# A change to a kernel

A Trainium2 kernel in raw Bass. Each change is traced through the code before it is run; then its result is given, and at the end why.

## The inputs

From the reference program:

~~~python
D_MODEL = 1024
BATCH = 1
SEQ = 512
DEPTH = 2
N_EVEN = (DEPTH + 1) // 2
N_ODD = DEPTH // 2
MEM_LEN = 256
NORM_EPS = 1e-6
MLA_HEADS = 8
MLA_NOPE = 64
MLA_ROPE = 32
MLA_QK = MLA_NOPE + MLA_ROPE
MLA_V = 64
MLA_Q_RANK = 384
MLA_KV_RANK = 256
ROPE_BASE = 10000.0
Q_BLOCK = 128
RW_HEADS = 8
RW_HEAD = 64
RW_DIM = RW_HEADS * RW_HEAD
RW_DECAY_LORA = 64
RW_AAA_LORA = 64
RW_GATE_LORA = 128
RW_LN_EPS = 64e-5
MLA_IN = MLA_Q_RANK + MLA_KV_RANK + MLA_ROPE
RW_IN = 3 * RW_DIM + RW_DECAY_LORA + RW_AAA_LORA + RW_GATE_LORA
EVEN_IN = MLA_IN + RW_IN
EVEN_MIX = MLA_HEADS * MLA_V + RW_DIM
SSM_INNER = 2 * D_MODEL
SSM_HEAD = 64
SSM_HEADS = SSM_INNER // SSM_HEAD
SSM_GROUPS = 4
SSM_STATE = 128
SSM_CONV = 4
SSM_CHUNK = 256
SSM_CONV_DIM = SSM_INNER + 2 * SSM_GROUPS * SSM_STATE
ODD_IN = SSM_INNER + SSM_CONV_DIM + SSM_HEADS
X_HEADS = 4
X_HEAD = 128
X_DIM = X_HEADS * X_HEAD
FFN_HIDDEN = -((-8 * D_MODEL) // (3 * 256)) * 256
CHUNK = 64
HEAD_DIM = 64
H_SPARSE = 8
def setup_inputs(seed=0):
    out = dict(first_inputs(seed))
    for name, value in second_inputs(seed + 1).items():
        if name != "x":
            out[name + "_2"] = value
    return out
def setup_inputs(seed=0):
    import zlib
    import numpy as np
    out = dict(_drawn_inputs(seed))
    spreads = {}
    factors = {'mla_q_norm': 6.497,
     'mla_kv_norm': 4.877,
     'mla_q_hnorm': 6.539,
     'mla_k_hnorm': 7.034,
     'rw_a0': 2.773,
     'rw_ln_b': 4.328,
     'ssm_conv_b': 2.854,
     'xa_norm_x': 6.011,
     'xa_norm_mem': 4.43,
     'xa_q_hnorm': 6.008,
     'xa_k_hnorm': 6.376,
     'mod_b_2': 4.435,
     'norm1_g_2': 7.006,
     'norm2_g_2': 5.481,
     'forget_bias_2': 2.905,
     'conv_b_2': 8.0,
     'final_g_2': 2.729}
    for name, (base, spread) in spreads.items():
        noise = np.random.default_rng([zlib.crc32(name.encode()), seed]).standard_normal(out[name].shape)
        drawn = base * np.exp(spread * noise) if base else spread * noise
        out[name] = jnp.asarray(drawn.astype(out[name].dtype))
    for name, factor in factors.items():
        out[name] = (out[name] * factor).astype(out[name].dtype)
    return out
~~~

## The kernel

This version passes the check below. Parts that the changes do not touch are left out, as marked.

~~~python
from contextlib import ExitStack
import numpy as np
import concourse.bass as bass
from concourse import mybir
F32 = mybir.dt.float32
F32R = mybir.dt.float32r
I32 = mybir.dt.int32
ALU = mybir.AluOpType
ACT = mybir.ActivationFunctionType
AX = mybir.AxisListType.X
ds = bass.ds
P = 128
S = 512
ST = S // P
# ... lines 15 to 20 left out
H_MLA, NOPE, ROPE, V_MLA = 8, 64, 32, 64
# ... lines 22 to 28 left out
INNER, GROUPS, STATE, SSM_H, CONV = 2048, 4, 128, 32, 4
XBC = INNER + 2 * GROUPS * STATE
# ... lines 31 to 41 left out
A_WORK = A_CONST + 5760
# ... lines 43 to 48 left out
    def __init__(self, W, widths, col0=0, pair=0, tokens=0, parts=None):
        self.KT = W.shape[0] // P
        self.view = W.rearrange("(t p) n -> p t n", p=P)
        self.widths, self.tokens = list(widths), tokens
        self.parts = []
        at = col0
# ... lines 55 to 70 left out
        self.eng, self.sem, self.base, self.n = eng, sem, 0, 0
# ... lines 72 to 79 left out
class K:
# ... lines 81 to 88 left out
        self.W = ctx.enter_context(nc.sbuf_tensor("work", [P, A_END - A_WORK], F32))
# ... lines 90 to 95 left out
        self.X = self.view(A_X, 8, 512)
# ... lines 97 to 100 left out
        self.at = 0
    def view(self, off, *dims):
        n = int(np.prod(dims))
        if off < A_WORK:
            assert off + n <= A_WORK, (off, dims)
            return self.shaped(self.A[:, off:off + n], dims)
        assert off + n <= A_END, (off, dims)
        return self.shaped(self.W[:, off - A_WORK:off - A_WORK + n], dims)
    def split_view(self, off, *dims):
        n = int(np.prod(dims))
        if (off, n) not in self.aliases:
            assert off + n <= (A_WORK if off < A_WORK else A_END), (off, dims)
            self.aliases[off, n] = self.nc.alloc_sbuf_tensor_at(f"split_{off}_{n}", [P, n], F32R,
                                                                offset=self.work_base + 4 * (off - A_WORK))
        return self.shaped(self.aliases[off, n][:, 0:n], dims)
# ... lines 116 to 178 left out
    def signals(self, n):
        out, self.free = self.free[:n], self.free[n:]
        return out if n > 1 else out[0]
class Stream:
# ... lines 183 to 214 left out
    def weights(self, s, half):
# ... lines 216 to 304 left out
        link = Link(dve, self.step)
# ... lines 306 to 340 left out
    flush, rate, after = None, 2, None
    def of(self, stream, job):
        self.stream, self.job = stream, job
    def signals(self, st):
        self.freed = st.signals(1)
# ... lines 346 to 364 left out
    def __init__(self, dst, after=None, flush=None, side=None, spreads=None):
        self.dst, self.after, self.flush, self.side, self.spreads = dst, after, flush, side, spreads
    def signals(self, st):
        self.freed = st.signals(1)
        if self.side:
            self.side.signals(st)
# ... lines 371 to 388 left out
    def __init__(self, T, src, hi, lo, after=None):
        self.T, self.src, self.hi, self.lo, self.after = T, src, hi, lo, after
    def signals(self, st):
        self.rounded, self.halved = st.signals(2)
# ... lines 393 to 411 left out
        self.k, self.T, self.src, self.gain, self.shift, self.turn = k, T, src, gain, shift, 0
# ... lines 413 to 420 left out
    def signals(self, st):
        (self.squared, self.summed, self.averaged, self.rooted, self.laid, self.spread, self.scaled, self.rounded,
         self.halved) = st.signals(9)
    def follow(self, norm, turn):
        self.turn = turn
# ... lines 426 to 435 left out
        self.bank = bank
# ... lines 437 to 504 left out
    def signals(self, st):
        self.rms.signals(st)
# ... lines 507 to 519 left out
        self.k, self.rms, self.gate, self.after, self.flush, self.rms_later = k, rms, gate, after, flush, rms_later
        self.ahead, self.rider = ahead, rider
    def signals(self, st):
        self.added = st.signals(1)
        if self.rms:
            self.rms.signals(st)
# ... lines 526 to 588 left out
        self.W = k.dram["mod_w_2"][l].rearrange("(t p) n -> p t n", p=P)
    def signals(self, st):
        self.first_loaded, self.second_loaded, self.first_used, self.summed, self.made, self.added = st.signals(6)
# ... lines 592 to 664 left out
class Forget:
# ... lines 666 to 672 left out
    def signals(self, st):
        self.step, self.ready, self.bent, self.summed, self.staged, self.turned, self.rounded, self.done = st.signals(8)
# ... lines 675 to 691 left out
        self.link = link = Link(dve, self.step)
# ... lines 693 to 710 left out
    def turn(self, pe, bank):
# ... lines 712 to 730 left out
    def __init__(self, k, heads, scale, work_at, hi, lo, dk, dv, key_tiles, ready, masked=False, idle_first=0):
        self.idle_first = idle_first
        self.k, self.heads, self.scale, self.hi, self.lo, self.ready = k, heads, scale, hi, lo, ready
        self.dk, self.dv, self.key_tiles, self.masked = dk, dv, key_tiles, masked
# ... lines 735 to 741 left out
        self.end = take.at
    def signals(self, st):
        (self.q_turned, self.q_ready, self.k_turned, self.k_ready, self.scored, self.peaked, self.exped, self.p_turned,
         self.p_taken, self.mixed, self.out_done, self.o_turned, self.o_rounded, self.o_ready, self.step) = st.signals(15)
# ... lines 746 to 916 left out
    def out(self, dve, link, u):
        h, t = divmod(u, ST)
        p, part = divmod(h, self.per)
        if t == 0 and part == 0 and p >= 2:
            dve.wait_ge(self.o_turned, p - 1)
        dve.wait_ge(self.mixed, u + 1)
        link.wait()
        dve.tensor_scalar(self.out_tiles[p % 2][:, t, part * self.dv:(part + 1) * self.dv],
                          self.bank(self.OB[u % 2])[:, 0:self.dv], self.inv[:, u % 8:u % 8 + 1], None,
                          ALU.mult).then_inc(self.out_done, 1)
# ... lines 927 to 930 left out
        H, link = len(self.heads), Link(dve, self.step)
# ... lines 932 to 956 left out
        self.k, self.heads, self.scale, self.hi, self.lo, self.aside = k, heads, scale, hi, lo, aside
        self.dk = self.dv = HD
        self.key_tiles, self.masked, self.per = (lambda t: t + 1), True, 2
        self.units = len(heads) * ST
        tiles = [k.split_view(at, S) for at in split_at]
        self.qs, self.kh, self.kl = tiles[0:2], tiles[2:4], tiles[4:6]
# ... lines 963 to 967 left out
    def signals(self, st):
        super().signals(st)
        self.q_rounded, self.k_rounded, self.q_staged, self.k_staged = st.signals(4)
# ... lines 971 to 1019 left out
        bank, q = self.bank(self.SB[u % 2])[:, 0:n], slice(t * P, (t + 1) * P)
# ... lines 1021 to 1059 left out
    def __init__(self, k, hid_hi, hid_lo, sg_at, rider, rider0, after=None, flush=None):
        self.k, self.hi, self.lo, self.after, self.flush = k, hid_hi, hid_lo, after, flush
        self.sg = k.view(sg_at, 4, S)
        self.rider, self.rider0 = rider, rider0
    def signals(self, st):
        self.bent, self.gated, self.made, self.rounded, self.halved = st.signals(5)
        if self.rider0 == 0:
            self.rider.signals(st)
# ... lines 1068 to 1115 left out
    def __init__(self, k, l, tile0, hid_hi, hid_lo, cv_at, sg_at, after=None, flush=None):
        self.k, self.l, self.tile0, self.hi, self.lo, self.after, self.flush = k, l, tile0, hid_hi, hid_lo, after, flush
        self.cv, self.sg = k.view(cv_at, 4, S), k.view(sg_at, 2, S)
    def signals(self, st):
        self.begun, self.tapped, self.bent, self.made, self.rounded, self.halved = st.signals(6)
# ... lines 1121 to 1179 left out
    def __init__(self, k, xbc, sg_at, after=None, flush=None, tile0=0, before=None):
        self.tile0, self.before = tile0, before
        self.k, self.xbc, self.sg, self.after, self.flush = k, xbc, k.view(sg_at, 4, S), after, flush
    def signals(self, st):
        self.begun, self.tapped, self.bent, self.made = st.signals(4)
# ... lines 1185 to 1236 left out
    def __init__(self, k, y, sg_at, norms, after=None, flush=None):
        self.k, self.y, self.sg, self.norms, self.after, self.flush = k, y, k.view(sg_at, 4, S), norms, after, flush
    def signals(self, st):
        self.bent, self.gated, self.made = st.signals(3)
        self.norms[0].signals(st)
        for turn, norm in enumerate(self.norms):
            norm.follow(self.norms[0], turn)
# ... lines 1244 to 1293 left out
    def __init__(self, G, after=None, flush=None):
        self.G, self.after, self.flush = G, after, flush
    def signals(self, st):
        self.gated = st.signals(1)
# ... lines 1298 to 1307 left out
    def __init__(self, G, first, hi, lo, after=None, flush=None):
        self.G, self.first, self.hi, self.lo, self.after, self.flush = G, first, hi, lo, after, flush
    def signals(self, st):
        self.gated, self.made, self.rounded, self.halved = st.signals(4)
# ... lines 1312 to 1352 left out
    link(dve.scalar_tensor_tensor(out=t, in0=v, scalar=-0.5, in1=r, op0=ALU.mult, op1=ALU.mult))
    link(dve.tensor_tensor(t, t, r, ALU.mult))
    link(dve.scalar_tensor_tensor(out=r, in0=t, scalar=1.5, in1=r, op0=ALU.add, op1=ALU.mult))
def norm(k, src, T, group, dst, sq, n_sq, ones, dim, eps=EPS, width=S, gain=None, shift=None, r=None, eps_op=ALU.add):
# ... lines 1357 to 1408 left out
def setup(k):
    nc, dram, PS = k.nc, k.dram, k.PS
    k.ident, k.ones = k.const(P), k.const(P)
# ... lines 1412 to 1452 left out
    k.pick, k.spread = k.const(ROW), k.const(P)
    k.mu_kept, k.ka_kept = k.const(14), k.const(RT)
    picks = k.view(at_tile(50), P)
# ... lines 1456 to 1458 left out
    at = A_WORK + n_tiles * P + ST * D
    pos_i = [k.view(at + ST * i, ST) for i in range(2)]
    freq = [k.view(at + 8, ROPE // 2), k.view(at + 8 + ROPE // 2, 8)]
    ang, turn, red = ([k.view(at + 64 + (2 * i + n) * ST * (ROPE // 2), ST * (ROPE // 2)) for n in range(2)]
                      for i in range(3))
    ROWS, N_DMA = [], 0
    with k.stage() as st:
# ... lines 1466 to 1544 left out
        def _(pe):
# ... lines 1546 to 1557 left out
            for t in range(n_tiles):
                pe.wait_ge(taken, n - 3)
                pe.transpose(PS[:, n % 4, 0:P], staging[:, t, :], k.ident).then_inc(turned, 1)
# ... lines 1561 to 1563 left out
            pe.transpose(PS[:, n % 4, 0:P], picks, k.ident).then_inc(turned, 1)
# ... lines 1565 to 1569 left out
        def _(dve):
# ... lines 1571 to 1578 left out
            dve.tensor_copy(k.pick, picks[:, 0:ROW]).then_inc(picked, 1)
            dve.wait_ge(placed, 32)
            for n, (theta, half) in enumerate(((10000.0, ROPE // 2), (500000.0, 8))):
                if n == 1:
                    for f in range(DT):
                        dve.wait_ge(turned, f + 1)
                        dve.tensor_copy(k.X[:, f, :], PS[:, f % 4, :]).then_inc(taken, 1)
# ... lines 1586 to 1651 left out
    def __init__(self, k, at=A_WORK):
        self.k, self.at = k, at
# ... lines 1654 to 1667 left out
        at, self.half = self.half + S // 2, None
        return self.k.view(at, a, b)
class MemHalves:
# ... lines 1671 to 1675 left out
    def signals(self, st):
        self.scaled, self.rounded, self.halved = st.signals(3)
    def more(self, block):
        pass
    def scalar(self, act, q, c):
        for _ in range(self.idle):
            yield
        for t in range(DT):
            act.wait_ge(self.scaled, t + 1)
            act.activation(self.hi(t), self.tmp[:, t % 3, :], ACT.Copy).then_inc(self.rounded, 1)
            yield
    def vector(self, dve, link, q, c):
        for _ in range(self.idle):
            yield
        for t in range(DT + 1):
            if t < DT:
                if t >= 3:
                    dve.wait_ge(self.halved, t - 2)
                dve.tensor_scalar(self.tmp[:, t % 3, :], self.k.memT[:, t, :], col(self.k, f"xa_norm_mem{self.l}", t), None,
                                  ALU.mult).then_inc(self.scaled, 1)
            if t >= 1:
                dve.wait_ge(self.rounded, t)
                dve.tensor_tensor(self.lo(t - 1), self.tmp[:, (t - 1) % 3, :], self.hi(t - 1),
                                  ALU.subtract).then_inc(self.halved, 1)
# ... lines 1700 to 1711 left out
    def signals(self, st):
        self.averaged, self.rooted, self.normed = st.signals(3)
# ... lines 1714 to 1734 left out
def cross_attention(k, plan, l, name, out_halves, opening, squares_at, rows_at, spare_at, halves_at, mem_at, mem_halves_at,
# ... lines 1736 to 1751 left out
    heads = [Head(q[:, :, n * X_HD:(n + 1) * X_HD], kv[:, :, n * X_HD:(n + 1) * X_HD],
                  lambda c, n=n: kv[:, c, 512 + n * X_HD:512 + (n + 1) * X_HD], None, n) for n in range(X_H)]
# ... lines 1754 to 1762 left out
    if l == 0:
        rms_next = x_norm(k, lambda t: col(k, "od_norm", t), odd_halves(k), dst=k.H)
        xbc = k.view(A_WORK, XBC // P, S)
        h = rms_next.hi, rms_next.lo
        dt, tmp, cum = odd_steps(k)
        mixed = Mixed(k, xbc, SCRATCH_AT + 7 * S, after=rms_next, flush=0)
# ... lines 1769 to 1780 left out
SCRATCH_AT = SG_AT + 4 * S
# ... lines 1782 to 1819 left out
    W, rw0 = d["ev_w_in"][0], Q_RANK + KV_RANK + ROPE
# ... lines 1821 to 1832 left out
    W = at_tile
# ... lines 1834 to 1852 left out
    heads = [Head(q[:, :, n * QK:(n + 1) * QK], kk[:, :, n * QK:(n + 1) * QK],
                  lambda t, n=n: v[:, t, n * V_MLA:(n + 1) * V_MLA], lambda t: k.causal[:, S - (t + 1) * P:S], n)
             for n in range(H_MLA)]
# ... lines 1856 to 1877 left out
class Latents(Finish):
    def __init__(self, k, c, rope, k_rope, after, q_norm, kv_norm, memory):
        self.k, self.c, self.rope, self.k_rope, self.after, self.memory = k, c, rope, k_rope, after, memory
        self.q_norm, self.kv_norm = q_norm, kv_norm
    def signals(self, st):
        self.freed, self.rope_taken, self.rope_turned, self.rope_ready = st.signals(4)
        self.q_norm.signals(st)
        self.kv_norm.signals(st)
    def await_free(self, eng, c):
        eng.wait_ge(self.freed, c + 1)
        if c == 1:
            eng.wait_ge(self.kv_norm.scaled, 2)
            eng.wait_ge(self.rope_ready, 1)
    def tensor(self, pe, c, t):
# ... lines 1892 to 1895 left out
        if c == 1 and t == 2:
            pe.wait_ge(self.memory.scaled, DT // 2)
# ... lines 1898 to 1907 left out
    def sum_kv(self, pe):
        pe.wait_ge(self.q_norm.scaled, 3)
# ... lines 1910 to 1913 left out
    def scalar(self, act, q, c):
# ... lines 1915 to 1921 left out
        if c == 0:
            self.stream.await_tile(act, q, 3)
            act.activation(self.rope, self.stream.bank(q, 3)[0:ROPE, :], ACT.Copy).then_inc(self.rope_taken, 1)
# ... lines 1925 to 1941 left out
        self.q, self.squares, self.latents, self.after = q, squares, latents, after
    def signals(self, st):
        self.squared = st.signals(1)
# ... lines 1945 to 1960 left out
class KeysValues(Finish):
    def __init__(self, kk, v, squares, after):
        self.kk, self.squares, self.after = kk, squares, after
        self.heads = kk.rearrange("p t (h d) -> p t h d", d=QK)
        self.v = v.rearrange("p t (h d) -> p t h d", d=V_MLA)
    def signals(self, st):
        self.taken, self.squared = st.signals(2)
    def await_free(self, eng, c):
        eng.wait_ge(self.taken, 4 * c + 4)
    def scalar(self, act, q, c):
        heads = slice(4 * c, 4 * c + 4)
        for t in range(ST):
# ... lines 1973 to 1975 left out
            act.activation(self.v[:, t, heads, :], bank[:, :, NOPE:], ACT.Copy).then_inc(self.taken, 1)
# ... lines 1977 to 1986 left out
class MemNorm:
# ... lines 1988 to 1996 left out
    def signals(self, st):
        self.turned, self.squared, self.summed, self.averaged, self.rooted, self.laid, self.spread, self.scaled = st.signals(8)
    def pair(self, i):
# ... lines 2000 to 2018 left out
    def spread_roots(self, pe):
        rows = self.k.PS[:, 6, MEM:2 * MEM]
        for m in range(MT):
            pe.wait_ge(self.laid, m + 1)
# ... lines 2023 to 2039 left out
    def vector(self, dve, link):
# ... lines 2041 to 2047 left out
        for m in range(MT):
            dve.tensor_scalar(self.diagonal[:, m, :], k.ident, self.root[:, m:m + 1], None, ALU.mult).then_inc(self.laid, 1)
# ... lines 2050 to 2053 left out
        for i in range(4):
            v = k.memT[:, 2 * i:2 * i + 2, :]
            dve.tensor_tensor(v, v, rows, ALU.mult).then_inc(self.scaled, 1)
            if i % 2:
                yield
class HeadPrep:
# ... lines 2060 to 2068 left out
    def signals(self, st):
        self.memory.signals(st)
        self.rope_spread, self.reduced, self.averaged, self.logged, self.rooted, self.normed = st.signals(6)
    def more(self, block):
        pass
    def scalar(self, act, q, c):
        yield from self.memory.scalar(act)
        for n in range(2):
# ... lines 2077 to 2081 left out
            act.activation(self.root[:, n, :], self.root[:, n, :], ACT.Exp, scale=-0.5).then_inc(self.rooted, 1)
# ... lines 2083 to 2124 left out
    def signals(self, st):
        self.begun, self.shifted = st.signals(2)
# ... lines 2127 to 2157 left out
class RwkvPrep:
# ... lines 2159 to 2163 left out
        def signals(self, st):
            pass
# ... lines 2166 to 2183 left out
    def signals(self, st):
        (self.loaded, self.squared, self.summed, self.averaged, self.logged, self.rooted, self.refined, self.made, self.taken,
         self.scanned, self.less, self.mixed, self.used, self.spread, self.placed, self.bonus_made, self.bonus_summed,
         self.bonus_taken, self.first_e, self.second_e, self.third_e, self.g_made) = st.signals(22)
# ... lines 2188 to 2227 left out
    def directions(self, act):
        d = self.k.dram
        act.dma_start(self.weights[0:64, :], d["rw_w2"][0]).then_inc(self.loaded, 16)
        act.dma_start(self.weights[64:128, :], d["rw_a2"][0]).then_inc(self.loaded, 16)
# ... lines 2232 to 2238 left out
    def scalar(self, act, q, c):
# ... lines 2240 to 2250 left out
        act.activation(self.root, self.t, ACT.Exp, scale=-0.5).then_inc(self.rooted, 1)
# ... lines 2252 to 2254 left out
        for t in range(RT):
            if t >= 2:
                act.wait_ge(self.used, t - 1)
            act.activation(self.mixes[t % 2], self.a[:, t, :], ACT.Identity, scale=col(k, "rw_k_a", t),
                           bias=k.ka_kept[:, t:t + 1]).then_inc(self.mixed, 1)
        yield
        for t in range(RT):
            act.wait_ge(self.less, t + 1)
            act.activation(self.lw[:, t, :], self.lw[:, t, :], ACT.Exp, scale=-self.E05).then_inc(self.third_e, 1)
            if t % 2:
                yield
        for n, t in enumerate((0, 3, 1, 2)):
# ... lines 2267 to 2270 left out
            act.activation(self.e[t], self.c[:, t, :], ACT.Exp, scale=-self.E05).then_inc(self.first_e, 1)
            act.wait_ge(self.first_e, n + 1)
            act.activation(self.c[:, t, :], self.c[:, t, :], ACT.Exp, scale=self.E05).then_inc(self.second_e, 1)
# ... lines 2274 to 2284 left out
    def vector(self, dve, link, _q, _c):
# ... lines 2286 to 2292 left out
        for t in range(RT):
            dve.wait_ge(self.taken, t + 1)
            dve.tensor_tensor_scan(self.c[:, t, :], self.mixes[0], self.lw[:, t, :], 0.0, ALU.mult, ALU.add).then_inc(self.scanned, 1)
            if t >= 1:
                dve.wait_ge(self.scanned, t)
                dve.tensor_tensor(self.lw[:, t - 1, :], self.c[:, t - 1, :], self.lw[:, t - 1, :],
                                  ALU.subtract).then_inc(self.less, 1)
# ... lines 2300 to 2302 left out
        dve.tensor_tensor(self.lw[:, RT - 1, :], self.c[:, RT - 1, :], self.lw[:, RT - 1, :], ALU.subtract).then_inc(self.less, 1)
# ... lines 2304 to 2307 left out
        for t in range(RT):
            dve.wait_ge(self.mixed, t + 1)
# ... lines 2310 to 2348 left out
class RwkvOut:
# ... lines 2350 to 2354 left out
    def signals(self, st):
        (self.summed, self.centered, self.squared, self.var_summed, self.averaged, self.logged, self.rooted, self.refined,
         self.bonus_spread, self.bonus_used, self.spread, self.ready, self.rounded, self.halved) = st.signals(14)
# ... lines 2358 to 2391 left out
    def scalar(self, act, q, c):
# ... lines 2393 to 2398 left out
        act.activation(self.root, self.t, ACT.Exp, scale=-0.5).then_inc(self.rooted, 1)
# ... lines 2400 to 2402 left out
        for t in range(RT):
            act.wait_ge(self.ready, t + 1)
            act.activation(self.hi(t), self.y[:, t, :], ACT.Copy).then_inc(self.rounded, 1)
            yield
    def vector(self, dve, link, q, c):
# ... lines 2408 to 2425 left out
        def rest(t):
            dve.wait_ge(self.rounded, t + 1)
            dve.tensor_tensor(self.lo(t), y[:, t, :], self.hi(t), ALU.subtract).then_inc(self.halved, 1)
# ... lines 2429 to 2439 left out
def recurrence(k, ka, kb, kk, kr, kv, lam, y, places, both):
# ... lines 2441 to 2510 left out
    def masked(m, n=P):
# ... lines 2512 to 2515 left out
    with k.stage() as st:
        made, shaped, copied, laid, zeroed, cleared, laid_beside, laid_first = st.signals(8)
        def need(eng, c, names, sem, name):
            eng.wait_ge(sem, names.index((name, c)) + 1)
        def clear(eng, v):
            eng.wait_ge(cleared, [i for i, z in enumerate(zeros_pool) if z is v][0] + 1)
# ... lines 2522 to 2540 left out
        def _(pe):
# ... lines 2542 to 2586 left out
            def weights(c, x):
# ... lines 2588 to 2703 left out
        def _(act):
# ... lines 2705 to 2707 left out
            def copy(c, name, dst, at, n):
                need(act, c, made_list, made, name)
                order.append((name, c))
                act.activation(dst, bank(at)[:, :, 0:n], ACT.Copy).then_inc(copied, 1)
            def spread(c, n, x):
# ... lines 2713 to 2718 left out
                act.activation(PAIR[x][:, :, FIRST], out[:, :, FIRST], ACT.Copy).then_inc(copied, 1)
# ... lines 2720 to 2722 left out
                act.activation(AT[x][i][LAST, :, LAST], out[LAST, :, FIRST], ACT.Copy).then_inc(copied, 1)
# ... lines 2724 to 2748 left out
        def _(dve):
# ... lines 2750 to 2762 left out
            def spread(c, n, x):
# ... lines 2764 to 2767 left out
                ins.then_inc(laid, 1)
# ... lines 2769 to 2824 left out
            def out(c, x):
                at = c * 2 * CH + x * CH
                wait(c, f"YF{x}")
                shape(c, f"YF{x}", dve.tensor_scalar(y[:, :, at:at + CH], bank(4 * x + 3, CH), 1.0, None, ALU.mult))
# ... lines 2829 to 2896 left out
class Steps(Finish):
# ... lines 2898 to 2901 left out
    def signals(self, st):
        self.freed, self.begun, self.bent = st.signals(3)
    def scalar(self, act, q, c):
        yield
        yield
        for n, function in enumerate((ACT.Exp, ACT.Ln)):
            act.wait_ge(self.begun, n + 1)
            act.activation(self.tmp, self.tmp, function).then_inc(self.bent, 1)
            yield
            yield
    def vector(self, dve, link, q, c):
        k, dt, tmp, cum = self.k, self.dt, self.tmp, self.cum
        self.stream.await_tile(dve, q, 0)
        dve.tensor_scalar(dt, self.stream.bank(q, 0)[0:SSM_H, :], k.dt_bias[0:SSM_H, :], None, ALU.add).then_inc(self.freed, 1)
# ... lines 2916 to 2920 left out
        dve.wait_ge(self.bent, 1)
        dve.tensor_scalar(tmp, tmp, 1.0, None, ALU.add).then_inc(self.begun, 1)
        yield
        dve.wait_ge(self.bent, 2)
# ... lines 2925 to 2930 left out
        mask, parts, ident, picks = self.spread_with
# ... lines 2932 to 2943 left out
        dve.tensor_scalar(ident, k.ident, 1.0, None, ALU.mult)
        dve.tensor_scalar(mask, k.upper.unsqueeze(1).to_broadcast([P, ST, P]), 1.0, -NEG, ALU.subtract, ALU.mult)
# ... lines 2946 to 2948 left out
def odd_spread(k):
    return (k.split_view(at_tile(41), ST, P), k.split_view(at_tile(40), S), k.split_view(at_tile(42), P),
            k.split_view(at_tile(42) + P, SSM_H))
def odd(k, plan):
    state_space(k)
    W = at_tile
    xbc = k.view(A_WORK, XBC // P, S)
    halves = odd_halves(k)
    split = Halves(DT, lambda t: k.H[:, t, :], *halves)
    his, lo = [k.split_view(at, 8, S) for at in (A_H, W(40))], k.split_view(A_WORK, INNER // P, S)
    y = (lambda t: his[t // 8][:, t % 8, :]), (lambda t: lo[:, t, :])
    def norm(g):
        return Rms(k, 4, lambda t: xbc[:, 4 * g + t, :], lambda t: col(k, "ssm_gnorm", 4 * g + t),
                   (lambda t: y[0](4 * g + t), lambda t: y[1](4 * g + t)), W(20), 4, W(48), lambda t: xbc[:, 4 * g + t, :], 4,
                   INNER // GROUPS)
    gated = SiluNormed(k, xbc, W(16), [norm(g) for g in range(GROUPS)], after=split)
    cross_attention(k, plan, 1, "od_out", y, split, W(24), W(48), W(28), W(50), W(58), W(32),
                    ahead=[(plan["od_z"], gated, *halves)], after=gated)
def state_space(k):
    nc, PS = k.nc, k.PS
    W = at_tile
    HG, NH, PAIRS = SSM_H // GROUPS, SSM_H, SSM_H // 2
    xbc = k.view(W(0), XBC // P, S)
    dt, _, cum = odd_steps(k)
    xt = [k.view(W(24 + 4 * i), ST, S) for i in range(2)]
    cb = [k.view(W(32 + i), S) for i in range(2)]
    dec = [k.view(W(34 + i), S) for i in range(4)]
    b_tok = k.view(W(38), 3, P)
# ... lines 2977 to 2994 stand in the diff
            turns_of.setdefault(n, []).append((kind, g, c, len(order), count[kind]))
            order.append((kind, count[kind]))
        for t in range(ST):
            plan_aux(-1, "X", 0, t)
        plan_aux(-1, "B", 0, 0)
        plan_aux(-1, "CB", 0, 0)
        for g in range(GROUPS):
# ... lines 3002 to 3024 stand in the diff
        def _(pe):
            def aux(kind, g, c, n, i):
                bank = PS[:, AUX[n % 3], :]
                if n >= 3:
                    before, j = order[n - 3]
                    pe.wait_ge(kinds[before][1], j)
                if kind == "X":
                    for t in range(4):
                        m = pe.transpose(bank[:, t * P:(t + 1) * P], xbc[:, 4 * g + t, c * P:(c + 1) * P], k.ident)
                elif kind == "B":
                    for t in range(3):
                        m = pe.transpose(bank[:, t * P:(t + 1) * P], xbc[:, 16 + g, t * P:(t + 1) * P], k.ident)
                elif kind == "CB":
                    for t in range(ST):
                        m = pe.matmul(bank[:, t * P:(t + 1) * P], xbc[:, 16 + g, t * P:(t + 1) * P], c_tile(g, t), start=True,
                                      stop=True)
                elif kind == "ST":
# ... lines 3042 to 3050 stand in the diff
                    pe.wait_ge(decayed, n - 1)
                pe.matmul(PS[:, n % 2, :], picks[0:96, n:n + 1].to_broadcast([96, P]), parts[0:96, :], start=True, stop=False)
                pe.matmul(PS[:, n % 2, :], ident, mask.rearrange("p t n -> p (t n)"), start=False, stop=True).then_inc(spread, 1)
            def mix(n):
                q, half = n // 2, slice(n % 2 * 64, n % 2 * 64 + 64)
                at = n % HG * 64
                if n % 2 == 0 and q >= 3:
                    pe.wait_ge(finished, q - 2)
# ... lines 3059 to 3073 stand in the diff
                                     k.ident[0:SSM_H, 0:SSM_H])
                m.then_inc(scanned, 1)
            spread_sums(0)
            spread_sums(1)
            for piece in turns_of[-1]:
                aux(*piece)
                if piece[3] == 0:
                    pe.wait_ge(prepared, 1)
                    pe.matmul(PS[:, 2, 0:P], ends, small[:, 1, :], start=True, stop=True).then_inc(ended, 1)
            for n in range(NH):
                if n + 2 < NH:
                    spread_sums(n + 2)
# ... lines 3086 to 3093 stand in the diff
                bank = PS[:, AUX[n % 3], :]
                if kind == "B":
                    act.wait_ge(b_turned, i)
                    if g >= 1:
                        act.wait_ge(grown, 3 * g)
                    act.activation(b_tok.rearrange("p t n -> p (t n)"), bank[:, 0:3 * P], ACT.Copy).then_inc(b_taken, 1)
                elif kind == "CB":
                    act.wait_ge(cb_made, i)
                    if g >= 2:
                        act.wait_ge(masked, (g - 1) * HG)
                    act.activation(cb[g % 2], bank, ACT.Copy).then_inc(cb_taken, 1)
# ... lines 3105 to 3113 stand in the diff
                    act.wait_ge(mixed, n - 3)
                for t in range(ST):
                    at = slice(t * P, (t + 1) * P)
                    ins = act.activation(dec[n % 4][:, at], PS[:, n % 2, at], ACT.Exp, bias=cum_tok[:, t * SSM_H + n:t * SSM_H + n + 1])
# ... lines 3118 to 3131 stand in the diff
        def _(pool):
            for g in range(GROUPS):
                for c in range(3):
                    pool.wait_ge(x_taken, ST * g + c + 1)
                    if g >= 1:
                        pool.wait_ge(grown, 3 * (g - 1) + c + 1)
                    if g == 0 and c == 0:
                        pool.wait_ge(bowed, 1)
                    pool.tensor_tensor(heads(xw[:, c, :], HG), heads(xt[g % 2][:, c, :], HG), of_group(to_end, c, g),
                                       ALU.mult).then_inc(weighed, 1)
                for c in range(2):
                    pool.wait_ge(stated, 3 * g + c + 1)
                    dst = faded if c == 0 else mid
                    if g >= 1:
# ... lines 3146 to 3151 stand in the diff
            def aux(kind, g, c, n, i):
                bank = PS[:, AUX[n % 3], :]
                if kind == "X":
                    dve.wait_ge(x_turned, i)
                    if g >= 2:
                        dve.wait_ge(mixed, (g - 1) * HG)
                        dve.wait_ge(weighed, 3 * (g - 1))
                    dve.tensor_tensor(heads(xt[g % 2][:, c, :], HG), heads(bank, HG), of_group(dt_tok, c, g),
                                      ALU.mult).then_inc(x_taken, 1)
                elif kind == "ST" and c > 0:
# ... lines 3162 to 3186 stand in the diff
            dve.wait_ge(scanned, 2)
            dve.tensor_scalar(cum_tok, PS[:, 4, 0:P], -1.0, None, ALU.mult).then_inc(prepared, 1)
            dve.wait_ge(step, 1)
            link.n = 1
            first = turns_of[-1]
            for piece in first[0:3]:
                aux(*piece)
# ... lines 3194 to 3201 stand in the diff
                if n + 1 < NH:
# ... lines 3203 to 3213 stand in the diff
    plan[f"gate{l}"] = Job(d["w_in_2"][l], [512] * 3 + [256] * 2, col0=N_TOK)
    plan[f"ba{l}"] = Job(d["w_branch_a_2"][l], [512] * 2)
    plan[f"bb{l}"] = Job(d["w_branch_b_2"][l], [512] * 2)
    plan[f"wout{l}"] = Job(d["w_out_2"][l], X_WIDTHS)
    add_ffn(plan, f"conv{l}", d["w_up_2"][l], d["w_down_2"][l])
# ... lines 3219 to 3240 left out
    def signals(self, st):
        pass
# ... lines 3243 to 3296 left out
class IndexScores:
# ... lines 3298 to 3308 left out
    def signals(self, st):
        self.doubled, self.turned, self.k_up, self.q_up, self.scored, self.bent, self.added, self.ready = st.signals(8)
# ... lines 3311 to 3323 left out
    def after_slice(self, pe, t):
# ... lines 3325 to 3335 left out
        if t == self.LAST:
            pe.wait_ge(self.bent, len(self.UNITS))
            return
        for n, h, q in self.batch(t):
            if n < len(self.BANK):
                pe.wait_ge(self.q_up, n + 1)
            else:
                pe.wait_ge(self.bent, n - len(self.BANK) + 1)
# ... lines 3344 to 3346 left out
    def take_q(self, act, i):
        act.wait_ge(self.turned, i + 2)
        act.activation(self.qT[i], self.bank(i), ACT.Copy).then_inc(self.q_up, 1)
    def scalar(self, act, q, c):
# ... lines 3351 to 3354 left out
        for t in range(1, self.LAST):
            for n, h, q in self.batch(t):
                act.wait_ge(self.scored, n + 1)
                if n >= 4:
                    act.wait_ge(self.added, n - 3)
                act.activation(self.rel[q][:, 0:(q + 1) * P], self.bank(n)[:, 0:(q + 1) * P], ACT.Relu,
                               scale=HD ** -0.5).then_inc(self.bent, 1)
            if t == self.LAST - 1:
                act.wait_ge(self.added, len(self.UNITS))
# ... lines 3364 to 3370 left out
    def vector(self, dve, link, q, c):
# ... lines 3372 to 3375 left out
        for n, (h, t) in enumerate(self.UNITS):
            dve.wait_ge(self.bent, n + 1)
            seen = self.score[:, t, 0:(t + 1) * P]
            dve.scalar_tensor_tensor(out=seen, in0=self.rel[t][:, 0:(t + 1) * P],
                                     scalar=self.T[:, t, OFF_WI + h:OFF_WI + h + 1], in1=seen, op0=ALU.mult,
                                     op1=ALU.add).then_inc(self.added, 1)
        if self.gains_of is not None:
            gains(dve, link, self.k, self.gains_of)
        dve.wait_ge(self.added, len(self.UNITS))
# ... lines 3385 to 3388 left out
    def signals(self, st):
        pass
# ... lines 3391 to 3403 left out
    def signals(self, st):
        pass
# ... lines 3406 to 3451 left out
class Out:
# ... lines 3453 to 3455 left out
    def signals(self, st):
        self.turned, self.taken, self.stored = st.signals(3)
# ... lines 3458 to 3465 left out
    def tensor(self, pe):
        for f in range(DT):
            pe.wait_ge(self.rms.scaled, f + 1)
# ... lines 3469 to 3473 left out
    def scalar(self, act, q, c):
        for f in range(DT):
            act.wait_ge(self.turned, f + 1)
            act.activation(self.y[:, :, f * P:(f + 1) * P], self.bank(f).rearrange("p (t n) -> p t n", n=P),
                           ACT.Copy).then_inc(self.taken, 1)
# ... lines 3479 to 3499 left out
~~~

## The check

Each version is built for the chip and then run in the instruction-level simulator with its race detector on. The run must end, and the outputs must be finite and agree with the reference within bounds. A version can fail by a data race, a semaphore race, a deadlock, NaN or inf, wrong values, a read of memory that it has not written, or a refusal by the build. The simulator fills memory that was never written with NaN and refuses most reads of bytes that still belong to an earlier tile.

## Change 1, to the kernel above

~~~diff
--- before.py
+++ after.py
@@ -2977,18 +2977,22 @@
     ends = k.view(W(38) + 3 * P, P)
     xw, state = k.view(W(50), 3, S), k.view(W(43), 3, S)
     faded, mid = k.view(W(46), S), k.view(W(39), S)
-    between = k.view(W(47), 3, S)
+    between = k.view(W(47), 4, 3 * P)
+    since, since_parts = k.view(W(58), 3 * P)[0:SSM_H, :], k.split_view(W(57), 3 * P)
+    since_low, since_rounded = k.view(W(55) + 160, 3 * P)[0:SSM_H, :], k.split_view(W(55) + 544, 3 * P)[0:SSM_H, :]
+    pairs = [k.split_view(at, HG, 64) for at in (W(53), W(59))]
     mask, parts, ident, picks = odd_spread(k)
     small = k.view(W(54), 3, P)
     dt_tok, cum_tok, end = (small[:, i, :] for i in range(3))
-    weights = k.view(W(55), 8 * SSM_H)
-    to_end, since, fade = weights[:, 0:96], weights[:, 96:192], weights[:, 192:256]
-    AUX = (5, 6, 7)
+    weights = k.view(W(55), 5 * SSM_H)
+    to_end, fade = weights[:, 0:96], weights[:, 96:160]
+    AUX, LAY = (5, 6, 7), (0, 1)
     with k.stage() as st:
         (step, prepared, bowed, scanned, ended, x_turned, x_taken, b_turned, b_taken, cb_made, cb_taken, weighed, grown, stated,
-         passed, mixed_in, scaled, spread, decayed, masked, mixed, finished, bent) = st.signals(23)
+         passed, mixed_in, scaled, sinced, factored, raised, paired, laid, spread, decayed, masked, mixed, finished,
+         added) = st.signals(28)
         turns_of, kinds = {}, {"X": (x_turned, x_taken), "B": (b_turned, b_taken), "CB": (cb_made, cb_taken), "ST": (grown, stated),
-                               "IN": (mixed_in, scaled)}
+                               "SP": (sinced, factored), "IN": (mixed_in, scaled)}
         order, count = [], {}
         def plan_aux(n, kind, g, c):
             count[kind] = count.get(kind, 0) + 1
@@ -3002,23 +3006,24 @@
             n = g * HG
             plan_aux(n, "ST", g, 0)
             plan_aux(n + 1, "ST", g, 1)
-            plan_aux(n + 1, "IN", g, 1)
             plan_aux(n + 2, "ST", g, 2)
-            plan_aux(n + 3, "IN", g, 2)
-            plan_aux(n + 4, "IN", g, 3)
+            for i, turn in enumerate((3, 4, 6, 7)):
+                plan_aux(n + turn, "SP", g, i)
+                plan_aux(n + turn, "IN", g, i)
             if g + 1 < GROUPS:
                 for t in range(ST):
                     plan_aux(n + (4 if t == 0 else 5), "X", g + 1, t)
                 plan_aux(n + 6, "B", g + 1, 0)
                 plan_aux(n + 6, "CB", g + 1, 0)
-        pairs_after = {g * HG + e: qs for g in range(GROUPS)
-                       for e, qs in ((4, (4 * g, 4 * g + 1)), (5, (4 * g + 2,)), (7, (4 * g + 3,)))}
         def y_bank(q):
             return PS[:, 2 + q % 3, :]
         def heads(v, h):
             return v.rearrange("p (h d) -> p h d", d=64)
         def of_group(v, c, g):
             return v[:, c * SSM_H + g * HG:c * SSM_H + (g + 1) * HG].unsqueeze(2).to_broadcast([P, HG, 64])
+        def add_states(eng, q):
+            late = xbc[:, q, P:S]
+            return eng.tensor_tensor(late, late, between[:, q % 4, :], ALU.add)
         def c_tile(g, c):
             return xbc[:, 20 + g, c * P:(c + 1) * P]
         @st.block.tensor
@@ -3042,9 +3047,16 @@
                     pe.wait_ge(b_taken, g + 1)
                     pe.wait_ge(weighed, 3 * g + c + 1)
                     m = pe.matmul(bank, b_tok[:, c, :], xw[:, c, :], start=True, stop=True)
+                elif kind == "SP":
+                    pe.wait_ge(laid, 1)
+                    pe.wait_ge(paired, g + 1)
+                    pair = pairs[g % 2][0:96, 2 * c:2 * c + 2, :].rearrange("p h d -> p (h d)")
+                    m = pe.matmul(bank[:, 0:3 * P], pair, since_parts[0:96, :], start=True, stop=True)
                 else:
-                    pe.wait_ge(stated, 3 * g + c)
-                    m = pe.matmul(bank, c_tile(g, c), state[:, c - 1, :], start=True, stop=True)
+                    pe.wait_ge(stated, 3 * g + 3)
+                    for t in range(3):
+                        m = pe.matmul(bank[:, t * P:(t + 1) * P], state[:, t, c * P:(c + 1) * P], c_tile(g, t + 1),
+                                      start=True, stop=True)
                 m.then_inc(kinds[kind][0], 1)
             def spread_sums(n):
                 if n >= 2:
@@ -3059,15 +3071,8 @@
                 pe.wait_ge(masked, n + 1)
                 for t in range(ST):
                     m = pe.matmul(y_bank(q)[half, t * P:(t + 1) * P], xt[n // HG % 2][:, t, at:at + 64],
-                                  dec[n % 4][:, t * P:(t + 1) * P], start=t == 0, stop=False)
+                                  dec[n % 4][:, t * P:(t + 1) * P], start=t == 0, stop=t == ST - 1)
                 m.then_inc(mixed, 1)
-            def add_between(q):
-                g = q // 4
-                pe.wait_ge(scaled, 3 * g + 3)
-                for c in range(1, ST):
-                    m = pe.matmul(y_bank(q)[:, c * P:(c + 1) * P], between[:, c - 1, q % 4 * P:(q % 4 + 1) * P], k.ident,
-                                  start=False, stop=c == ST - 1)
-                m.then_inc(bent, 1)
             for i, src in enumerate((dt, cum)):
                 for t in range(ST):
                     m = pe.transpose(PS[:, 3 + i, t * SSM_H:(t + 1) * SSM_H], src[0:SSM_H, t * P:(t + 1) * P],
@@ -3086,8 +3091,6 @@
                 for piece in turns_of.get(n, ()):
                     aux(*piece)
                 mix(n)
-                for q in pairs_after.get(n, ()):
-                    add_between(q)
         @st.block.scalar
         def _(act):
             def aux(kind, g, c, n, i):
@@ -3105,9 +3108,14 @@
                 elif kind == "ST" and c == 0:
                     act.wait_ge(grown, i)
                     if g >= 1:
-                        act.wait_ge(mixed_in, 3 * g)
+                        act.wait_ge(mixed_in, 4 * g)
                         act.wait_ge(passed, 2 * g)
                     act.activation(state[:, 0, :], bank, ACT.Copy).then_inc(stated, 1)
+                elif kind == "SP":
+                    act.wait_ge(sinced, i)
+                    if g >= 1:
+                        act.wait_ge(added, 4 * (g - 1) + c + 1)
+                    act.activation(between[:, c, :], bank[:, 0:3 * P], ACT.Copy).then_inc(factored, 1)
             def decays(n):
                 act.wait_ge(spread, n + 1)
                 if n >= 4:
@@ -3118,14 +3126,24 @@
                 ins.then_inc(decayed, 1)
             act.wait_ge(prepared, 1)
             decays(0)
+            def lay_pairs(g):
+                if g >= 2:
+                    act.wait_ge(sinced, 4 * (g - 1))
+                ones = picks[0:96, g * HG:(g + 1) * HG].unsqueeze(2).to_broadcast([96, HG, 64])
+                act.activation(pairs[g % 2][0:96, :, :], ones, ACT.Copy).then_inc(paired, 1)
             act.wait_ge(prepared, 2)
             act.activation(weights, weights, ACT.Exp).then_inc(bowed, 1)
             for piece in turns_of[-1]:
                 aux(*piece)
             decays(1)
+            lay_pairs(0)
+            act.wait_ge(prepared, 3)
+            act.activation(since, since, ACT.Exp).then_inc(raised, 1)
             for n in range(NH):
                 if n + 2 < NH:
                     decays(n + 2)
+                if n % HG == 0 and n:
+                    lay_pairs(n // HG)
                 for piece in turns_of.get(n, ()):
                     aux(*piece)
         @st.block.gpsimd
@@ -3146,6 +3164,10 @@
                         pool.wait_ge(stated, 3 * (g - 1) + c + 2)
                     pool.tensor_tensor(heads(dst, HG), heads(state[:, c, :], HG), of_group(fade, c, g),
                                        ALU.mult).then_inc(passed, 1)
+                for q in range(4 * (g - 1), 4 * g) if g >= 1 else ():
+                    pool.wait_ge(scaled, q + 1)
+                    pool.wait_ge(finished, q + 1)
+                    add_states(pool, q).then_inc(added, 1)
         @st.block.vector
         def _(dve):
             link = Link(dve, step)
@@ -3162,25 +3184,31 @@
                     dve.wait_ge(grown, i)
                     dve.wait_ge(passed, 2 * g + c)
                     if g >= 1:
-                        dve.wait_ge(mixed_in, 3 * g)
+                        dve.wait_ge(mixed_in, 4 * g)
                     dve.tensor_tensor(state[:, c, :], bank, (faded, mid)[c - 1], ALU.add).then_inc(stated, 1)
                 elif kind == "IN":
+                    dve.wait_ge(factored, i)
                     dve.wait_ge(mixed_in, i)
-                    if g == 0 and c == 1:
-                        dve.wait_ge(bowed, 1)
-                    if g >= 1:
-                        dve.wait_ge(bent, 4 * g)
-                    dve.tensor_tensor(heads(between[:, c - 1, :], HG), heads(bank, HG), of_group(since, c - 1, g),
-                                      ALU.mult).then_inc(scaled, 1)
+                    dve.tensor_tensor(between[:, c, :], bank[:, 0:3 * P], between[:, c, :], ALU.mult).then_inc(scaled, 1)
             def mask_head(n):
                 dve.wait_ge(decayed, n + 1)
                 dve.wait_ge(cb_taken, n // HG + 1)
                 dve.tensor_tensor(dec[n % 4], dec[n % 4], cb[n // HG % 2], ALU.mult).then_inc(masked, 1)
             def out(q):
-                dve.wait_ge(bent, q + 1)
+                dve.wait_ge(mixed, 2 * q + 2)
                 y = xbc[:, q, :]
                 dve.scalar_tensor_tensor(out=y, in0=y, scalar=k.dcol[:, q:q + 1], in1=y_bank(q), op0=ALU.mult,
                                          op1=ALU.add).then_inc(finished, 1)
+            def lay_since(n):
+                if n == 0:
+                    dve.wait_ge(raised, 1)
+                    link(dve.tensor_scalar(since_parts[0:32, :], since, 1.0, None, ALU.mult))
+                    link(dve.tensor_tensor(since_low, since, since_parts[0:32, :], ALU.subtract))
+                    link(dve.tensor_scalar(since_rounded, since_low, 1.0, None, ALU.mult))
+                else:
+                    dve.tensor_scalar(since_parts[32:64, :], since_low, 1.0, None, ALU.mult)
+                    link(dve.tensor_tensor(since_low, since_low, since_rounded, ALU.subtract))
+                    dve.tensor_scalar(since_parts[64:96, :], since_low, 1.0, None, ALU.mult).then_inc(laid, 1)
             dve.tensor_copy(ends, k.ident[:, P - 1:P].to_broadcast([P, P]))
             dve.wait_ge(scanned, 1)
             dve.tensor_copy(dt_tok, PS[:, 3, 0:P]).then_inc(step, 1)
@@ -3194,8 +3222,10 @@
             dve.wait_ge(ended, 1)
             link(dve.tensor_copy(end, PS[:, 2, 0:P]))
             dve.tensor_tensor(to_end, cum_tok[:, 0:96], end[:, 0:96], ALU.subtract)
-            dve.tensor_tensor(since, end[:, 0:96], cum_tok[:, 32:128], ALU.subtract)
             dve.tensor_tensor(fade, end[:, 0:64], end[:, 32:96], ALU.subtract).then_inc(prepared, 1)
+            starts = cum[0:SSM_H, P - 1:S - 1].rearrange("p (t n) -> p t n", n=P)[:, :, 0:1]
+            dve.tensor_tensor(since.rearrange("p (t n) -> p t n", n=P), cum[0:SSM_H, P:S].rearrange("p (t n) -> p t n", n=P),
+                              starts.to_broadcast([SSM_H, 3, P]), ALU.subtract).then_inc(prepared, 1)
             aux(*first[3])
             mask_head(0)
             for n in range(NH):
@@ -3203,11 +3233,16 @@
                     mask_head(n + 1)
                 for piece in turns_of.get(n, ()):
                     aux(*piece)
-                for q in pairs_after.get(n - 1, ()):
-                    out(q)
+                if n % 2 == 0 and n:
+                    out(n // 2 - 1)
+                if n in LAY:
+                    lay_since(n)
             gains(dve, link, k, 0)
-            for q in pairs_after[NH - 1]:
-                out(q)
+            out(PAIRS - 1)
+            for q in range(PAIRS - 4, PAIRS):
+                dve.wait_ge(scaled, q + 1)
+                dve.wait_ge(finished, q + 1)
+                add_states(dve, q)
 def add_second(plan, d, l):
     if l == 0:
         add_tokens(plan, d, 0)
~~~

### Trace

1. The hunks in order.
- Buffers: `between` goes from 3×512 to 4×384 words at W(47). `since`, `since_parts`, `since_low`, `since_rounded` and two `pairs` are new, at W(58), W(57), W(55)+160, W(55)+544, W(53) and W(59). `weights` shrinks to 160 columns.
- Signals go from 23 to 28. `bent` goes; `sinced, factored, raised, paired, laid, added` come.
- Plan: four SP/IN pairs per group at turns 3, 4, 6, 7; `pairs_after` is removed; `add_states` is new.
- PE: SP matmul, transposed IN, `stop=t == ST - 1` in `mix`, `add_between` removed.
- ACT: SP copy, `lay_pairs`, Exp of `since`.
- Pool: `add_states` for the previous group.
- DVE: IN multiply, `out` on `mixed`, `lay_since`, `since` from `cum`, four final adds.

2. Space and names. `between` is 4·384 = 1536 words, the same as 3·512. `weights` ends at W(55)+160, `since_low` at +544, and `since_rounded` at +928, below W(57) at +1024. `since_parts` ends inside W(57), `since` inside W(58), and the pairs fill W(53) and W(59). No printed view of this function overlaps them. The places of `dt` and `cum` are in `odd_steps`, which is left out. The signal tuple counts 14 + 13 + 1 = 28, matching the call.

3. Algebra. Formerly the factor was `end - cum_tok`, with `cum_tok` = −cum, so cum[t] minus the last cum of the chunk before. Now `starts` takes elements 127, 255 and 383 of `cum`, the same. SP has K=96: three rounded parts of `since`, against ones where row p selects head p mod 32. Output row 64h+d receives that head's factor. IN has lhsT `state[:, t, c*P:(c+1)*P]` and rhs C of chunk t+1, giving [channel, token], the layout of `xbc[:, q, P:S]`. The values agree.

4. PSUM. The three IN matmuls each start on disjoint columns of one bank. By the Trainium skill's PSUM page a start clears bits and not data, so earlier columns survive. In `mix`, t=0 starts and t=1..3 overwrite cleared columns; the two heads use quadrants 0-1 and 2-3. Does removing `add_between` free a y bank early? `out(q)` waits `mixed` 2q+2, both heads, and `mix` for q≥3 waits `finished` q−2. At n=6 bank 2 is reused after out(0), issued at DVE turn 2. Closed.

5. Startup. DVE raises `prepared` to 1, 2 (fade) and 3 (since). ACT waits 1, 2, 3 in that order. The weights Exp covers exactly `to_end` 96 + `fade` 64 columns. `raised` 1 precedes `lay_since(0)`; `laid` comes at DVE turn 1, and the first SP is at PE turn 3. `picks` is already read by PE at the head of this stage. Closed.

6. Pairs. `lay_pairs(0)` and (1) use fresh slots. `lay_pairs(2)` waits `sinced` 4, all reads of slot 0; `lay_pairs(3)` waits 8. PE waits `paired` g+1. Closed.

7. `between`. At g=0, c=0: ACT writes, `factored` 1; PE `mixed_in` 1; DVE waits both, multiplies, `scaled` 1. Pool at g=1 waits `scaled` q+1 and `finished` q+1, then `added`. ACT at g=1, c=0 waits `added` 1, and at g=3, c=3 waits 12, which Pool reaches with q=11. DVE adds q=12..15 itself after `scaled` q+1 and `finished` q+1. Every reader of a slot is waited for.

8. Cycle? Pool reaches its adds of g=1 after `stated` 5, raised about turn 9; out(3) is at turn 8, SP of g=1 at turn 11. No operation that Pool needs for these adds sits behind ACT's `added` wait. In turn 6, CB waits on SP2's copy, which depends on the same earlier adds. PE's IN waits `stated` 3g+3, made by turn 2 of the group. `state` rewrites wait `mixed_in` 4g, the new total. The last group needs no lookahead. No deadlock.

9. Two writers of `stated`: ACT for c=0, then DVE for c=1 only after `passed` 2g+1, which Pool raises after `stated` 3g+1. Ordered.

10. Operands. `since_low` and `since` start in quadrant 0, so no DVE instruction here has two SBUF inputs in different quadrants. Outputs at partitions 32 and 64 have single quadrant-0 inputs. Pool touches only SBUF.

11. `lay_since`, same engine. At n=0, `link(...)` follows each instruction: hi written, low written, rounded written, so all three read-after-writes are waited. At n=1 the lines are `dve.tensor_scalar(since_parts[32:64, :], since_low, 1.0, None, ALU.mult)`, with no increment and no wait, then `link(dve.tensor_tensor(since_low, since_low, since_rounded, ALU.subtract))`. The second writes the bytes the first reads. The link wait stands after the writer, not between the two.

12. Does anything order that write after the read? Nothing but DVE program order. The Trainium skill's VectorE page says DRAIN is no visibility fence and measures stale read-after-write; it gives no hazard for write-after-read. The kernel's own handling is telling. In RwkvPrep, ACT reads `self.c[:, t, :]` into `self.e[t]`, then has `act.wait_ge(self.first_e, n + 1)` before rewriting `self.c` in place; that wait orders only a same-engine read before a write. MemHalves does likewise on DVE: `dve.wait_ge(self.halved, t - 2)` before `tmp[:, t % 3, :]` is rewritten, where ACT's reader is already covered by `rounded`. The changed pair lacks such a wait.

13. The third instruction reads `since_low` after the link, and `laid` follows it on the in-order queue, so PE's read of `since_parts` is ordered. The exposed access is only the overwrite of `since_low`.

14. Weighing. Values, counters, banks and progress close. The remaining fault is the unwaited overwrite at turn 1, on every schedule if the detector asks for a semaphore between a same-engine read and a following write, as the two waits in step 12 suggest. If queue order suffices for it, the version should pass; the placement of `cum` stays unseen. The forecast is a data race on `since_low`, held with moderate confidence.

Verdict before the run: it fails with a data race (chance of passing: 49 in 100).

### Result

The version deadlocked.

~~~text
DeadlockException: Deadlock detected!
simulate(): machine quiescent with 42 timeline(s) still parked — deadlock:
  core 0 I-12203: parked on SemWait { wait: SyncWait { sync_type: semaphore, id: 116, ant_name: Some("stage0_signal16"), wait_mode: sem_ge_imm, wait_value: Some(3), wait_reg: None }, receive_overhead_ns: 29 }
  core 0 I-12736: parked on SemWait { wait: SyncWait { sync_type: semaphore, id: 122, ant_name: Some("stage0_signal22"), wait_mode: sem_ge_imm, wait_value: Some(8), wait_reg: None }, receive_overhead_ns: 4 }
  core 0 I-12973: parked on SemWait { wait: SyncWait { sync_type: semaphore, id: 106, ant_name: Some("stage0_signa
~~~

## Trying a fix

Counted from zero in the tuple, `stage0_signal16` is `scaled` and `stage0_signal22` is `spread`; the third entry is cut. `plan_aux` numbers a piece by call order, but PE runs pieces by turn. The new loop over `(3, 4, 6, 7)` plans all of group 0's SP/IN pieces, 9 to 16, before the X of turn 4, which becomes 17. There PE waits on `order[14]`, the third IN: `scaled` 3. That IN runs at turn 6, behind this wait. PE never reaches `spread_sums(7)` in turn 5, so ACT's `decays(7)` parks on `spread` 8. Planning must follow execution. Moving X, B and CB into the loop at their turns keeps every chosen turn and the bank rotation; the initial pieces are already in order.

~~~diff
--- before.py
+++ after.py
@@ -3011,9 +3011,10 @@
                 plan_aux(n + turn, "SP", g, i)
                 plan_aux(n + turn, "IN", g, i)
-            if g + 1 < GROUPS:
-                for t in range(ST):
-                    plan_aux(n + (4 if t == 0 else 5), "X", g + 1, t)
-                plan_aux(n + 6, "B", g + 1, 0)
-                plan_aux(n + 6, "CB", g + 1, 0)
+                if g + 1 < GROUPS and turn == 4:
+                    for t in range(ST):
+                        plan_aux(n + (4 if t == 0 else 5), "X", g + 1, t)
+                if g + 1 < GROUPS and turn == 6:
+                    plan_aux(n + 6, "B", g + 1, 0)
+                    plan_aux(n + 6, "CB", g + 1, 0)
         def y_bank(q):
             return PS[:, 2 + q % 3, :]
~~~

Each group now has the order ST0 to ST2, SP0, IN0, SP1, IN1, X0 to X3, SP2, IN2, B, CB, SP3, IN3. Every piece waits on one three places earlier that has already been issued. CB waits on SP2 in its own turn, but ACT copies SP2 first, and Pool's adds are reached in the preceding turns. Counts per kind and space do not change. The overwrite of `since_low` and the unseen place of `cum` remain the main risks. Chance of passing: 77 in 100.

The patched version passed the check.

The pass confirms that this patch cures the deadlock and that `since_low` raises no race in this check; the patched version was not run on a chip. It adds no wait and gives up no part of the change. One correction: "Each group now has the order" fails for the last group, which has no X, B or CB. The names read for `stage0_signal16` and `stage0_signal22` rest on the left-out filling of `self.free`; the counts 3 and 8 in the message agree with them.

## Why change 1 failed

The deciding rule comes from the code: a wait on `order[n - 3]` is safe only if that piece is issued earlier in the same PE queue. Before the change, each group's plan calls stood in turn order, which kept it so. A chip would hang too (not run): matmuls start in program order, and an unsatisfiable wait is among the usual causes in the Trainium skill's "Debugging Trainium Hangs".

The trace in hindsight. Step 8 went wrong. It closed with "No deadlock" after following chiefly `added`, `stated` and `mixed_in`; no step numbered the pieces in the order in which `plan_aux` appends them. It took plan order to be turn order. Its "CB waits on SP2's copy" is false for the failing version: group 1's CB is 22 and waits for order[19], an X piece. It holds in the patched version, where CB is 20 and SP2 is 17. Listing group 0's turns in plan order from the first SP gives 3, 3, 4, 4, 6, 6, 7, 7, 4, and the step back to 4 shows the fault.

Steps 11 to 14 suspected a race on `since_low`. The patched version keeps those lines and passed with the race detector on, so the check raises no race there. Waits found elsewhere in the kernel did not prove that one was required here. Step 14's claims that "counters" and "progress" close fall with step 8, and so does its statement that the version should pass if queue order suffices: the check raises no race on that pair, and the version still deadlocked.

To carry over. When a change adds pieces to a plan whose append number selects a bank and a wait on the piece three earlier, while a separate turn decides issue, write number and turn side by side for one group and the start of the next, and check that no piece has an earlier turn than the piece three before it.
